# Transformer layer with three gated mixers, adaptive normalisation and feed-forward

A Trainium2 kernel in raw Bass, and a series of changes to it. Each change is traced through the code, then its result is given.

The kernel runs one layer over T = 512 tokens of width D = 1024: normalisation with conditioning, three mixers (`rw`, `hg`, `da`), gated merging, a feed-forward part and a final norm. SyncE streams weight panels into three `raw` slots; ScalarE and VectorE split each weight panel other than the `ada` ones into `whi` and `wlo` over two ring slots, and TensorE multiplies them into eight PSUM banks ordered by `bank_full` and `bank_free`. Most working buffers are placed by `at` at fixed kilobyte offsets of one arena, so several of them share bytes, and only semaphores order their reuse across engines. Pool loads `x` and several small inputs, copies the level masks from `lev_f32` (40 KB) into the uint8 tile `lev_mask`, and later fills `ARz`. Vector uses `lev_mask` as the predicate of `copy_predicated` in the `rw` and `hg` mixers.

## The inputs

The reference program's inputs, by name, type and shape:

~~~text
x: float32 [1, 512, 1024]
c: float32 [1, 1024]
positions: int32 [1, 512]
ada_w: float32 [1, 1024, 6144]
ada_b: float32 [1, 6144]
norm_mix_w: float32 [1, 1024]
norm_ffn_w: float32 [1, 1024]
w_in: float32 [1, 1024, 8448]
da_lambda: float32 [1, 4, 64]
da_subln_w: float32 [1, 128]
hg_lb: float32 [1, 512]
hg_norm_w: float32 [1, 128]
rw_mu: float32 [1, 1792]
rw_w0: float32 [1, 512]
rw_w2: float32 [1, 64, 512]
rw_a0: float32 [1, 512]
rw_a2: float32 [1, 64, 512]
rw_g2: float32 [1, 128, 512]
rw_k_k: float32 [1, 512]
rw_k_a: float32 [1, 512]
rw_r_k: float32 [1, 8, 64]
rw_gn_w: float32 [1, 512]
rw_gn_b: float32 [1, 512]
rw_v0: float32 [0, 512]
rw_v1: float32 [0, 512, 32]
rw_v2: float32 [0, 32, 512]
w_branch_a: float32 [1, 512, 1024]
w_branch_b: float32 [1, 512, 1024]
w_branch_c: float32 [1, 512, 1024]
w_out: float32 [1, 1024, 1024]
ffn_w_in: float32 [1, 1024, 5632]
ffn_w_out: float32 [1, 2816, 1024]
final_norm_w: float32 [1024]
~~~

## The kernel

This version passes the check below. Parts that the changes do not touch are left out, as marked.

~~~python
from contextlib import ExitStack
import concourse.bass as bass
from concourse import mybir
F32 = mybir.dt.float32
F32R = mybir.dt.float32r
U8 = mybir.dt.uint8
I32 = mybir.dt.int32
ALU = mybir.AluOpType
ACT = mybir.ActivationFunctionType
AX_X = mybir.AxisListType.X
P = 128
D = 1024
T = 512
KC = D // P
TB = T // P
FFN = 2816
EPS = 1e-6
GN_EPS = 64e-5
DECAY = 0.6065306597126334
LAM_INIT = 0.2
TWO_PI = 6.283185307179586
TURN = (6.28125, 0.0019350051879882812, 3.0198680e-07)
ROUND = 12582912.0
LEVELS = 7
DA_Q, DA_K, DA_V, HG_F, HG_I, HG_Q, HG_G, RW_U, GATES = 0, 512, 1024, 1536, 2048, 2560, 3072, 3584, 5376
V_MU, V_W0, V_A0, V_KK, V_KA, V_RK, V_GNW, V_GNB, V_HGN, V_SUB, V_NM, V_NF, V_C, V_ADAB = (
    0, 14, 18, 22, 26, 30, 34, 38, 42, 43, 44, 52, 60, 68)
NVEC = 116
C_ID, C_PERM, C_ONES, C_BLK, C_MASK, C_MA, C_MB, C_LOW = 0, 128, 256, 384, 512, 1024, 1152, 1280
C_FREQ, C_EPS, C_GEPS, C_HPI, C_SEL, C_SELT = 1408, 1409, 1410, 1411, 1412, 1444
NCONST = C_SELT + 512
RAW = 3
RING = 2
BANKS = 8
SEMAPHORES = (
    "act", "angles", "c act", "constants in", "cos sin", "d hi", "d lo", "da hi", "da lo", "da out", "da p",
    "da rstd", "da sq", "down k", "dve", "ffn sig", "final rstd", "final weight in", "gate bias in",
    "h block", "h hi", "h lo", "hg -|z|", "hg e_b", "hg e_last", "hg e_left", "hg e_rel", "hg hi",
    "hg k_left", "hg key", "hg last", "hg left", "hg lev", "hg ln", "hg ls-z", "hg out", "hg rel",
    "hg rstd", "hg split", "hg sq", "hg state", "hidden", "lam dot", "lam exp", "lambda in", "lora in",
    "masks in", "masks", "max", "merged", "mg hi", "mg sum", "mg taken", "normed", "panel hi", "panel taken",
    "panel used", "pool", "positions in", "roped", "rw arz", "rw centred", "rw e_a", "rw e_bk", "rw e_r",
    "rw factor", "rw hi", "rw k_k", "rw kk2", "rw lora", "rw mixed", "rw norm", "rw out", "rw prev",
    "rw ready", "rw rkk", "rw rstd", "rw split", "rw sq", "rw ss", "rw state", "rw sums", "rw x", "stored",
    "u_prev zero", "vectors", "vectors in", "x again", "x in", "x1 ready", "x2 ready", "y ready",
)
def panel_stream(w_in, ada_w, wbr, w_out, f_in, f_out):
    def stationary(w, col, kc=KC):
        return w.rearrange("(k p) n -> p k n", p=P)[:, 0:kc, col:col + 256]
    def moving(w, half, col):
        return w.rearrange("(k p) n -> p k n", p=P)[:, 4 * half:4 * half + 4, col:col + 512]
    out = [("ada", stationary(ada_w, 256 * n)) for n in range(8)]
    mixers = [("w", stationary(w_in, RW_U + 256 * n)) for n in range(7)]
    mixers += [("w", stationary(w_in, base + 256 * n)) for base in (HG_F, HG_Q, HG_G) for n in range(2)]
    mixers += [("w", moving(w_in, half, HG_I)) for half in range(2)]
    mixers += [("w", stationary(w_in, DA_Q + 256 * n)) for n in range(4)]
    mixers += [("w", moving(w_in, half, DA_V)) for half in range(2)]
    late = [("ada", stationary(ada_w, 256 * n)) for n in range(8, 24)]
    for panel in mixers:
        out.append(panel)
        if late:
            out.append(late.pop(0))
# ... lines 63 to 73 left out
    def __init__(self):
        self.of, self.count, self.next, self.used = {}, [0] * BANKS, 0, BANKS
    def rotate(self, n):
        self.used, self.next = n, 0
    def add(self, *name, bank=None):
        if bank is None:
            bank = self.next
            self.next = (bank + 1) % self.used
        self.of[name] = (bank, self.count[bank])
        self.count[bank] += 1
def bank_plan():
# ... lines 85 to 91 left out
    def late_ada():
        if late:
            b.add("ada", late.pop(0))
# ... lines 95 to 102 left out
    for c in range(TB):
        for x in range(3):
            b.add("rw tok", c, x)
        for g in range(2):
            for hl in range(4):
                b.add("rw sc", c, g, hl)
            b.add("rw n", c, g)
        for i in range(1, LEVELS):
            for g in range(2):
                b.add("rw t", c, g, i)
            for g in range(2):
                if i < LEVELS - 1:
                    b.add("rw p", c, g, i)
                b.add("rw pt", c, g, i)
# ... lines 117 to 129 left out
    late_ada()
    for lev in range(LEVELS + 1):
        for c in range(TB):
            b.add("hg sc", lev, c)
    for c in range(TB):
        b.add("hg tok", c)
# ... lines 136 to 178 left out
def panel_ends():
    ends = [("bank", ("rw", 2 * n + 1)) for n in range(7)]
    ends += [("bank", ("hg", 2 * n + 1)) for n in range(6)]
    ends += [("panel used", 1), ("bank", ("hg v", TB - 1))]
    ends += [("bank", ("da", 2 * n + 1)) for n in range(4)]
    ends += [("panel used", 2), ("bank", ("da v", TB - 1))]
    for j in range(4):
        ends += [("bank", ("gate", j, g, 1)) for g in range(3)]
        ends += [("bank", ("branch", j, g, 1)) for g in range(3)]
    for n in range(2):
        ends += [("panel used", 3 + n), ("bank", ("out", n, TB - 1))]
    for j in range(FFN // 256):
        ends += [("bank", ("ffn", j, which, 1)) for which in range(2)]
    ends += [("down k", 2 * j + 2) for j in range(FFN // 256)]
    return ends
def build(nc, x, ada_w, w_in, wba, wbb, wbc, w_out, f_in, f_out, w2, a2, g2,
          vecs, consts, levels, gate_b, final_w, lam, positions, out):
    panels = panel_stream(w_in, ada_w, (wba, wbb, wbc), w_out, f_in, f_out)
    plan = bank_plan()
    with ExitStack() as ctx:
        def sb(name, shape, dt=F32):
            return ctx.enter_context(nc.sbuf_tensor(name, shape, dt))
# ... lines 201 to 205 left out
        cst = sb("cst", [P, NCONST])
        lev_mask = sb("lev_mask", [P, 2 * LEVELS + 1, P], U8)
        vrow = sb("vrow", [NVEC, P])
        vc = sb("vc", [P, NVEC])
        ca = sb("ca", [P, KC])
        small = sb("small", [P, 160])
        ada_cols = sb("ada_cols", [P, 48])
        gmul = sb("gmul", [P, 2, KC])
        gate_row = sb("gate_row", [P, 2, D])
        ada_acc = sb("ada_acc", [P, 2, 256])
        base = -(-nc.sbuf_base // 64) * 64
        size = (nc.sbuf_usable_end - base) // 64 * 64 - 64
        sb("arena_fence", [P, size // 4 - 16])
        def at(name, kb, shape, dt=F32):
            n = 2 if dt == U8 else 4
            for extent in shape[1:]:
                n *= extent
            assert kb * 1024 + n <= size, (name, kb + n / 1024, size / 1024)
            return nc.alloc_sbuf_tensor_at(name, shape, dt, offset=base + kb * 1024)
        x_in = at("x_in", 0, [P, TB, D])
        x_norm = at("x_norm", 16, [P, TB, D])
        h_tmp = at("h_tmp", 32, [P, 2, T])
        lev_f32 = at("lev_f32", 40, [P, 2 * LEVELS + 1, P])
        oc_hi = at("oc_hi", 0, [P, 4, T], F32R)
        oc_lo = at("oc_lo", 8, [P, 4, T], F32R)
        R = at("R", 16, [P, 4, T])
        K = at("K", 24, [P, 4, T])
        V = at("V", 32, [P, 4, T])
        A = at("A", 40, [P, 4, T])
        B = at("B", 48, [P, 4, T])
        gate_lo = at("gate_lo", 56, [P, T])
        bonus = at("bonus", 58, [8, T])
        lora_w = at("lora_w", 60, [P, 2, T])
        lora_in = at("lora_in", 64, [P, T])
        u_prev = at("u_prev", 66, [P, 2, T + 1])
        decay = at("decay", 71, [P, 4, T])
        cum = at("cum", 79, [P, 4, T])
        tmp = at("tmp", 87, [P, 4, T])
        ARz = at("ARz", 64, [P, 4, 2, 2, P])
        tok = at("tok", 72, [P, 3, T])
        SC = [at("sc0", 78, [P, 4, T]), at("sc1", 0, [P, 4, T])]
        X = at("X", 8, [P, 2, T])
        XT = at("XT", 12, [P, 2, T])
        LX = at("LX", 86, [P, 2, T])
        rhs_u = at("rhs_u", 90, [P, 2, 256])
        U = at("U", 92, [P, 2, 256])
        M = at("M", 94, [P, 4, 64])
# ... lines 253 to 256 left out
        Z = at("Z", 16, [P, 4, T])
# ... lines 258 to 264 left out
        ST = at("ST", 80, [P, TB, 4, P])
# ... lines 266 to 282 left out
        mg_lo = at("mg_lo", 76, [P, KC, T], F32R)
        mg = at("mg", 92, [P, 2, T])
        mg_tmp = at("mg_tmp", 96, [P, T])
        x1 = at("x1", 0, [P, TB, D])
# ... lines 287 to 294 left out
        psum = [ctx.enter_context(nc.psum_tensor(f"bank{b}", [P, T], F32)) for b in range(BANKS)]
        bank_full = [ctx.enter_context(nc.semaphore(f"bank{b}_full")) for b in range(BANKS)]
        bank_free = [ctx.enter_context(nc.semaphore(f"bank{b}_free")) for b in range(BANKS)]
        raw_loaded = [ctx.enter_context(nc.semaphore(f"raw{s}_loaded")) for s in range(RAW)]
        sems = {name: ctx.enter_context(nc.semaphore(name.replace(" ", "_"))) for name in SEMAPHORES}
        def full(eng, *use):
            bank, k = plan.of[use]
            eng.wait_ge(bank_full[bank], k + 1)
            return psum[bank]
        def bank_of(*use):
            return psum[plan.of[use][0]]
        class Line:
            def __init__(self, eng, own):
                self.eng, self.own, self.count = eng, own, {}
            def __call__(self, instruction, signals=None, frees=None):
                if frees is not None:
                    bank, k = plan.of[frees]
                    instruction.then_inc(bank_free[bank], 1)
                    self.eng.wait_ge(bank_free[bank], k + 1)
                    return
                name = signals or self.own
                self.count[name] = self.count.get(name, 0) + 1
                instruction.then_inc(sems[name], 1)
                self.eng.wait_ge(sems[name], self.count[name])
            def signal(self, name, n=1):
                self.count[name] = self.count.get(name, 0) + n
                self.eng.sem_inc(sems[name], n)
            def wait(self, name, count):
                self.eng.wait_ge(sems[name], count)
# ... lines 324 to 326 left out
        def slot_released(eng, m):
            kind, what = ends[m]
            if kind == "bank":
                full(eng, *what)
            else:
                eng.wait_ge(sems[kind], what)
        def loaded(eng, n):
            eng.wait_ge(raw_loaded[n % RAW], 16 * (n // RAW + 1))
            a, cols = panels[n][1].shape[1:]
            return raw[:, n % RAW, 0:a * cols]
        def bcast(ap, *shape):
            return ap.to_broadcast(list(shape))
        def blocks(tile):
            return tile[:, :, :].rearrange("p a (b t) -> p (a b) t", t=P)
        ident = cst[:, C_ID:C_ID + P]
        ones = cst[:, C_ONES:C_ONES + P]
        pair_ones = cst[:, C_BLK:C_BLK + P]
        SS, RSTD, OM_MU, OM_KA, BREF, BLAST, FAC, HLAST, MX, NB, SUM, RS, LR, NLAM, SUBW = (
            0, 4, 8, 22, 26, 42, 58, 74, 90, 92, 94, 96, 98, 100, 101)
        def col(k, n=1):
            return small[:, k:k + n]
        def blk16(k):
            return small[:, k:k + 16]
        block = ctx.enter_context(nc.Block())
        @block.sync
        def _(sp):
            sp.dma_start(vrow[:, :], vecs).then_inc(sems["vectors in"], 16)
            sp.dma_start(cst[:, :], consts).then_inc(sems["constants in"], 16)
            for n, (kind, src) in enumerate(panels):
                if n >= RAW:
                    sp.wait_ge(sems["panel taken"], n - RAW + 1)
                a, cols = src.shape[1:]
                dst = raw[:, n % RAW, 0:a * cols].rearrange("p (a n) -> p a n", a=a)
                sp.dma_start(dst, src).then_inc(raw_loaded[n % RAW], 16)
        @block.gpsimd
        def _(pool):
            pool.dma_start(x_in[:, :, :], x.rearrange("(b p) d -> p b d", p=P)).then_inc(sems["x in"], 16)
            pool.dma_start(lev_f32[:, :, :], levels.rearrange("p (l c) -> p l c", c=P)).then_inc(sems["masks in"], 16)
            for g in range(2):
                pool.dma_start(gate_row[:, g, :], gate_b[3 * D * g + 2 * D:3 * D * g + 3 * D].rearrange(
                    "(a n) -> a n", a=1).to_broadcast([P, D])).then_inc(sems["gate bias in"], 16)
            pool.dma_start(lora_w[0:64, 0, :], w2).then_inc(sems["lora in"], 16)
            pool.dma_start(lora_w[64:128, 0, :], a2).then_inc(sems["lora in"], 16)
            pool.dma_start(lora_w[:, 1, :], g2).then_inc(sems["lora in"], 16)
            line = Line(pool, "pool")
            line.wait("masks in", 16)
            line(nc.gpsimd.tensor_copy(lev_mask[:, :, :], lev_f32[:, :, :]), "masks")
            line.wait("rw ready", 1)
            line(nc.gpsimd.memset(ARz[0:64, :, 1, :, :], 0.0))
            line(nc.gpsimd.memset(ARz[64:128, :, 0, :, :], 0.0))
            for c in range(TB):
                if c:
                    full(pool, "rw m", c - 1, 1)
                ts = slice(c * P, c * P + P)
                for par in range(2):
                    rows = slice(64 * par, 64 * par + 64)
                    line(nc.gpsimd.tensor_copy(ARz[rows, :, par, 0, :], A[rows, :, ts]), "rw arz")
                    line(nc.gpsimd.tensor_copy(ARz[rows, :, par, 1, :], R[rows, :, ts]), "rw arz")
            full(pool, "hg ss", 3)
            line.wait("hg split", 4)
            pool.dma_start(pos_i[:, :], positions.rearrange("(a n) -> a n", a=1).to_broadcast([P, T])
                           ).then_inc(sems["positions in"], 16)
            pool.dma_start(lam_in[:, :], lam.rearrange("(a n) -> a n", a=1).to_broadcast([P, 256])
                           ).then_inc(sems["lambda in"], 16)
            full(pool, "branch", 3, 2, 1)
            pool.dma_start(x1[:, :, :], x.rearrange("(b p) d -> p b d", p=P)).then_inc(sems["x again"], 16)
            line.wait("x1 ready", 2 * TB)
            pool.dma_start(final_row[:, :], final_w.rearrange("(a n) -> a n", a=1).to_broadcast([P, D])
                           ).then_inc(sems["final weight in"], 16)
            for tb in range(TB):
                line.wait("y ready", tb + 1)
                pool.dma_start(out[tb * P:tb * P + P, :], y[:, tb, :]).then_inc(sems["stored"], 16)
            line.wait("stored", 16 * TB)
        @block.scalar
        def _(act):
# ... lines 402 to 404 left out
            def split_hi():
                m = split_next[0]
                split_next[0] += 1
                if m >= len(weights):
                    return
                src = loaded(act, weights[m])
                if m >= RING:
                    slot_released(act, m - RING)
                line(do(whi[:, m % RING, 0:src.shape[1]], src, ACT.Copy), "panel hi")
            def norm(k, src, dst):
                for tb in range(TB):
# ... lines 416 to 420 left out
                for tb in range(TB):
                    line(do(dst[:, tb, :], src[:, tb, :], ACT.Copy, scale=col(RSTD + tb)), "normed")
                for kc in range(KC):
                    line.wait("h block", 8 * k + kc + 1)
                    tmp_ = (h_tmp2 if k else h_tmp)[:, kc % 2, :]
                    line(do(hhi[:, kc, :], tmp_, ACT.Copy), "h hi")
            line.wait("vectors", 1)
            line(do(ca[:, :], vc[:, V_C:V_C + KC], ACT.Silu), "c act")
# ... lines 429 to 462 left out
            for c in range(TB):
# ... lines 464 to 466 left out
                for g in range(2):
                    ps = full(act, "rw n", c, g)
                    line(do(LX[:, g, :], ps[:, :], ACT.Copy, scale=-1.0), frees=("rw n", c, g))
                for i in range(1, LEVELS):
                    for g in range(2):
                        ps = full(act, "rw t", c, g, i)
# ... lines 473 to 489 left out
            line.wait("rw out", 4)
            line(do(oc_hi[:, :, :], epi2[:, :, :], ACT.Copy), "rw hi")
            line.wait("rw split", 1)
            for n in range(6):
# ... lines 494 to 510 left out
            for i in range(LEVELS):
                line.wait("hg rel", i + 1)
                line(do(Z[:, :, :], Z[:, :, :], ACT.Abs))
                line(do(Z[:, :, :], Z[:, :, :], ACT.Exp, scale=-1.0), "hg e_rel")
            line.wait("hg lev", LEVELS)
            line(do(Z[:, :, :], Hb[:, :, :], ACT.Exp), "hg e_b")
            line.wait("hg left", 1)
# ... lines 518 to 549 left out
            for h in range(4):
                for i in range(TB):
                    n = (i + 1) * P
                    for m in range(2):
                        u = 2 * (4 * h + i) + m
                        line.wait("max", u + 1)
                        if u >= 4:
                            full(act, "da pt", *divmod(4 * h + i - 2, TB))
# ... lines 558 to 571 left out
                line.wait("da out", h + 1)
                line(do(oa_hi[:, h, :], att[:, :], ACT.Copy), "da hi")
            line.wait("da lo", 4)
            for j in range(4):
                for g in range(3):
                    split_hi()
                    for m in range(2):
                        ps = full(act, "gate", j, g, m)
                        if j and g == 0 and m == 0:
                            line.wait("mg taken", 6 * j)
                        line(do(sg[:, g, m, :], ps[:, :], ACT.Sigmoid), frees=("gate", j, g, m))
                for g in range(3):
                    split_hi()
                for m in range(2):
                    line.wait("mg sum", 2 * j + m + 1)
                    line(do(mg_hi[:, 2 * j + m, :], mg[:, m, :], ACT.Copy), "mg hi")
            for n in range(4):
                split_hi()
# ... lines 590 to 599 left out
            for j in range(FFN // 256):
                for k in range(2):
                    kk = 2 * j + k
                    if kk >= 2:
                        line.wait("down k", kk - 1)
                    line(do(d_hi[:, k, :], hid[:, kk, :], ACT.Copy), "d hi")
                split_hi()
            for tb in range(TB):
# ... lines 608 to 613 left out
        def _(dve):
            line = Line(dve, "dve")
            v = nc.vector
            stream_next, split_next, taken = [0], [0], [0]
            def tt(out_, a, b, op):
                return v.tensor_tensor(out_, a, b, op)
            def stt(out_, a, s_, b, op0, op1):
                return v.scalar_tensor_tensor(out=out_, in0=a, scalar=s_, in1=b, op0=op0, op1=op1)
            def ts(out_, a, s1, op0, s2=None, op1=None):
                if op1 is None:
                    return v.tensor_scalar(out_, a, s1, None, op0)
                return v.tensor_scalar(out_, a, s1, s2, op0, op1)
            def release(*use):
                dve.sem_inc(bank_free[plan.of[use][0]], 1)
            def ada_sum(n, i):
                src = loaded(dve, i).rearrange("p (k n) -> p k n", k=KC)
                acc = ada_acc[:, n % 2, :]
                if n >= 2:
                    full(dve, "ada", n - 2)
                line(ts(acc, src[:, 0, :], ca[:, 0:1], ALU.mult))
                for k in range(1, KC):
                    line(stt(acc, src[:, k, :], ca[:, k:k + 1], acc, ALU.mult, ALU.add),
                         "panel taken" if k == KC - 1 else None)
            def ada_out(n):
                ps = full(dve, "ada", n)
                section = n // 4
                if section in (2, 5):
                    row = gate_row[:, section // 3, (n % 4) * 256:(n % 4) * 256 + 256]
                    line(tt(row, ps[:, 0:256], row, ALU.add), frees=("ada", n))
                else:
                    line(tt(ada_cols[:, 2 * n:2 * n + 2], ps[:, 0:2], vc[:, V_ADAB + 2 * n:V_ADAB + 2 * n + 2],
                            ALU.add), frees=("ada", n))
            def take_panel():
                m = split_next[0]
                split_next[0] += 1
                if m >= len(weights):
                    return
                i = weights[m]
                src = loaded(dve, i)
                line.wait("panel hi", m + 1)
                n = src.shape[1]
                line(tt(wlo[:, m % RING, 0:n], src, whi[:, m % RING, 0:n].bitcast(F32), ALU.subtract), "panel taken")
                if i + 1 < len(panels) and panels[i + 1][0] == "ada":
                    ada_sum(8 + taken[0], i + 1)
                    taken[0] += 1
            def normed_blocks(k):
                line(stt(gmul[:, k, :], ada_cols[:, 24 * k + 8:24 * k + 16], 1.0,
                         vc[:, (V_NF if k else V_NM):(V_NF if k else V_NM) + KC], ALU.add, ALU.mult))
                for kc in range(KC):
                    ps = full(dve, "h", k, kc)
                    tmp_ = (h_tmp2 if k else h_tmp)[:, kc % 2, :]
                    line(ts(tmp_, ps[:, :], gmul[:, k, kc:kc + 1], ALU.mult,
                            ada_cols[:, 24 * k + kc:24 * k + kc + 1], ALU.add), frees=("h", k, kc))
                    line.signal("h block", 1)
                    line.wait("h hi", 8 * k + kc + 1)
                    line(tt(hlo[:, kc, :], tmp_, hhi[:, kc, :].bitcast(F32), ALU.subtract), "h lo")
            ps = full(dve, "vectors")
            line(v.tensor_copy(vc[:, :], ps[:, 0:NVEC]), "vectors")
            release("vectors")
            line(ts(col(OM_MU, 14), vc[:, V_MU:V_MU + 14], -1.0, ALU.mult, 1.0, ALU.add))
            line(ts(col(OM_KA, 4), vc[:, V_KA:V_KA + 4], -1.0, ALU.mult, 1.0, ALU.add))
            line(ts(col(SUBW), vc[:, V_SUB:V_SUB + 1], 1.0 - LAM_INIT, ALU.mult))
            line(v.memset(u_prev[:, :, 0:1], 0.0), "u_prev zero")
            line.wait("c act", 1)
            dve.wait_ge(sems["gate bias in"], 32)
            for n in range(8):
                ada_sum(n, n)
                if n:
                    ada_out(n - 1)
            ada_out(7)
            take_panel()
            normed_blocks(0)
            line.wait("masks", 1)
            for n in range(7):
                take_panel()
                for b in (2 * n, 2 * n + 1):
                    line.wait("rw prev", b + 1)
                    ps = bank_of("rw", b)
                    dst = (R[:, b, :] if b < 4 else K[:, b - 4, :] if b < 8 else V[:, b - 8, :] if b < 12
                           else lora_in[:, :] if b == 12 else gate_lo[:, :])
                    line(stt(dst, ps[:, :], col(OM_MU + b), u_prev[:, b % 2, 0:T], ALU.mult, ALU.add), "rw mixed")
                    release("rw", b)
                ada_out(8 + n)
            for c in range(4):
                line(ts(A[:, c, :], K[:, c, :], vc[:, V_KK + c:V_KK + c + 1], ALU.mult),
                     "rw k_k" if c == 3 else None)
            for c in range(4):
                full(dve, "rw kk", c)
                line(ts(tmp[:, c, :], bank_of("rw kk", c)[:, :], 1e-24, ALU.max), frees=("rw kk", c))
            line.signal("rw ss", 4)
            line.wait("rw norm", 1)
            line(v.reciprocal(tmp[:, :, :], tmp[:, :, :]))
            line(tt(A[:, :, :], A[:, :, :], tmp[:, :, :], ALU.mult))
            for c in range(4):
# ... lines 708 to 715 left out
            for n in range(16):
                line(v.tensor_tensor_scan(blocks(cum)[:, n, :], ones, blocks(decay)[:, n, :], 0.0,
                                          ALU.mult, ALU.add))
            line(v.tensor_copy(blk16(BREF), blocks(cum)[:, :, 63]))
            line(v.tensor_copy(blk16(BLAST), blocks(cum)[:, :, P - 1]))
            line(tt(decay[:, :, :], cum[:, :, :], decay[:, :, :], ALU.subtract))
            middle = bcast(blk16(BREF).unsqueeze(2), P, 16, P)
            line(tt(blocks(decay), blocks(decay), middle, ALU.subtract))
            line(tt(blocks(cum), blocks(cum), middle, ALU.subtract))
            line(tt(blk16(FAC), blk16(BLAST), blk16(BREF), ALU.subtract))
            fac = blk16(FAC).rearrange("p (a c) -> p a c", c=TB)
            ref = blk16(BREF).rearrange("p (a c) -> p a c", c=TB)
            line(tt(fac[:, :, 0:TB - 1], fac[:, :, 0:TB - 1], ref[:, :, 1:TB], ALU.add), "rw sums")
            line.wait("rw e_r", 1)
            line(tt(R[:, :, :], R[:, :, :], tmp[:, :, :], ALU.mult))
            line.wait("rw e_a", 1)
            line(tt(A[:, :, :], A[:, :, :], decay[:, :, :], ALU.mult))
            line.wait("rw e_bk", 1)
            line(tt(B[:, :, :], B[:, :, :], cum[:, :, :], ALU.mult))
            line(tt(K[:, :, :], K[:, :, :], cum[:, :, :], ALU.mult))
            line.wait("rw factor", 1)
            line.wait("masks", 1)
            line(v.memset(M[:, :, :], 0.0), "rw state")
            line.signal("rw ready", 1)
            def four(ap):
                return ap.rearrange("p (h t) -> p h t", h=4)
            def lmask(i, upper):
                return bcast(lev_mask[:, 2 * i + upper, :].unsqueeze(1), P, 4, P)
            id4 = bcast(ident.unsqueeze(1), P, 4, P)
            for c in range(TB):
                for g in range(2):
                    for hl in range(4):
                        ps = full(dve, "rw sc", c, g, hl)
                        line(tt(SC[g][:, hl, :], ps[:, :], cst[:, C_MASK:C_MASK + T], ALU.mult),
                             frees=("rw sc", c, g, hl))
                for g in range(2):
                    bank, k = plan.of[("rw n", c, g)]
                    dve.wait_ge(bank_free[bank], k + 1)
                    line(v.tensor_copy(four(X[:, g, :]), id4))
                    line(v.tensor_copy(four(XT[:, g, :]), id4))
                    line(v.copy_predicated(four(XT[:, g, :]), lmask(0, 1), SC[g][:, :, 0:P]))
                    line(v.copy_predicated(four(X[:, g, :]), lmask(0, 0), four(LX[:, g, :])), "rw x")
                for i in range(1, LEVELS):
                    for g in range(2):
                        if i < LEVELS - 1:
                            ps = full(dve, "rw p", c, g, i)
                            line(v.copy_predicated(four(X[:, g, :]), lmask(i, 0), four(ps[:, :])),
# ... lines 763 to 793 left out
            line.signal("rw out", 4)
            line.wait("rw hi", 1)
            line(tt(oc_lo[:, :, :], epi2[:, :, :], oc_hi[:, :, :].bitcast(F32), ALU.subtract), "rw split")
            for n in range(6):
# ... lines 798 to 817 left out
            def halves(tile, s):
                return tile[:, :, :].rearrange("p a (n s) -> p (a n) s", s=2 * s)
            def rel(i):
                s = 1 << i
                hb = halves(Hb, s)
                line(tt(halves(Z, s), hb, bcast(hb[:, :, s - 1:s], P, 1024 // s, 2 * s), ALU.subtract), "hg rel")
            def gather(lev, mask):
                for c in range(TB):
                    ps = full(dve, "hg sc", lev, c)
                    line(v.copy_predicated(ST[:, c, :, :], bcast(mask.unsqueeze(1), P, 4, P), four(ps[:, :])),
                         frees=("hg sc", lev, c))
            for i in range(LEVELS):
                s = 1 << i
                rel(i)
                if i == 0:
                    line.wait("hg key", 1)
                    gather(0, lev_mask[:, 2 * LEVELS, :])
                else:
                    gather(i, lev_mask[:, 2 * (i - 1) + 1, :])
                line.wait("hg e_rel", i + 1)
                z, q, k = halves(Z, s), halves(Hq, s), halves(Hk, s)
                line(tt(halves(q_lev, s)[:, :, s:], q[:, :, s:], z[:, :, s:], ALU.mult))
                line(tt(halves(k_lev, s)[:, :, :s], k[:, :, :s], z[:, :, :s], ALU.mult), "hg lev")
            gather(LEVELS, lev_mask[:, 2 * LEVELS - 1, :])
            line.wait("hg e_b", 1)
            line(tt(Hq[:, :, :], Hq[:, :, :], Z[:, :, :], ALU.mult))
# ... lines 844 to 862 left out
            for h in range(4):
                line.wait("hg hi", h + 1)
                line(tt(ob_lo[:, h, :], q_lev[:, h, :], ob_hi[:, h, :].bitcast(F32), ALU.subtract), "hg split")
            for n in range(4):
# ... lines 867 to 900 left out
            for h in range(4):
# ... lines 902 to 915 left out
                line(stt(att[:, :], att[:, :], col(SUBW), att2[:, :], ALU.mult, ALU.mult), "da out")
                line.wait("da hi", h + 1)
                line(tt(oa_lo[:, h, :], att[:, :], oa_hi[:, h, :].bitcast(F32), ALU.subtract), "da lo")
            for j in range(4):
# ... lines 920 to 933 left out
                for m in range(2):
                    line.wait("mg hi", 2 * j + m + 1)
                    line(tt(mg_lo[:, 2 * j + m, :], mg[:, m, :], mg_hi[:, 2 * j + m, :].bitcast(F32),
                            ALU.subtract), "merged")
# ... lines 938 to 957 left out
            for j in range(FFN // 256):
                for k in range(2):
                    kk = 2 * j + k
                    line.wait("d hi", kk + 1)
                    line(tt(d_lo[:, k, :], hid[:, kk, :], d_hi[:, k, :].bitcast(F32), ALU.subtract), "d lo")
                take_panel()
# ... lines 964 to 973 left out
        def _(pe):
# ... lines 975 to 979 left out
            def begin(*use):
                bank, k = plan.of[use]
                assert k == started[bank], use
                started[bank] += 1
                if k:
                    pe.wait_ge(bank_free[bank], k)
                return psum[bank]
            def end(instruction, *use):
                instruction.then_inc(bank_full[plan.of[use][0]], 1)
            def mm(out_, lhsT, rhs, start=True, stop=True):
                return t.matmul(out_, lhsT, rhs, start=start, stop=stop, skip_group_check=True)
            def next_panel():
                m = m_next[0]
                m_next[0] += 1
                pe.wait_ge(sems["panel taken"], weights[m] + 1)
                return m % RING
            def split3(ps, w, x_, first, last):
                mm(ps, w[0], x_[0], first, False)
                mm(ps, w[0], x_[1], False, False)
                return mm(ps, w[1], x_[0], False, last)
            def stationary_unit(slot, m, xs, kcs, *use):
                ps = begin(*use)
                for k in range(kcs):
                    at_ = slice(256 * k + P * m, 256 * k + P * m + P)
                    last = split3(ps[:, :], (whi[:, slot, at_], wlo[:, slot, at_]),
                                  (xs[0][:, k, :], xs[1][:, k, :]), k == 0, k == kcs - 1)
                end(last, *use)
            def moving_units(xs, uses):
                tiles = [begin(*u) for u in uses]
                for half in range(2):
# ... lines 1010 to 1018 left out
                    if not half:
                        last.then_inc(sems["panel used"], 1)
            def ada(n):
                pe.wait_ge(sems["panel taken"], ada_at[n] + 1)
                ps = begin("ada", n)
                acc = ada_acc[:, n % 2, :]
                if n // 4 in (2, 5):
                    last = mm(ps[:, 0:256], ones, acc)
                else:
                    for m in range(2):
                        last = mm(ps[:, m:m + 1], acc[:, P * m:P * m + P], ones[:, 0:1])
                end(last, "ada", n)
            def late_ada():
                ada(ada_next[0])
                ada_next[0] += 1
            def transposes(k, src):
                pe.wait_ge(sems["normed"], TB * (k + 1))
                for kc in range(KC):
                    ps = begin("h", k, kc)
                    for tb in range(TB):
                        last = t.transpose(ps[:, tb * P:tb * P + P], src[:, tb, kc * P:kc * P + P], ident)
                    end(last, "h", k, kc)
            def wait(name, count):
                pe.wait_ge(sems[name], count)
# ... lines 1043 to 1074 left out
            for c in range(TB):
# ... lines 1076 to 1094 left out
                def heads(g):
                    return [(hl, slice(hl * P, hl * P + P)) for hl in range(4)]
                for i in range(1, LEVELS):
                    for g in range(2):
                        wait("rw x", 2 * LEVELS * c + 2 * (i - 1) + g + 1)
                        ps = begin("rw t", c, g, i)
                        for hl, at_ in heads(g):
# ... lines 1102 to 1128 left out
                for g in range(2):
                    wait("rw x", 2 * LEVELS * (c + 1) - 1 + g)
                    bank, k = plan.of[("rw r", c, g)]
                    pe.wait_ge(bank_free[bank], k + 1)
# ... lines 1133 to 1182 left out
            for lev in range(LEVELS + 1):
                if lev:
                    wait("hg lev", lev)
                q, k_ = (q_lev, k_lev) if lev else (Hq, Hk)
                for c in range(TB):
                    ps = begin("hg sc", lev, c)
                    for h in range(4):
                        last = mm(ps[:, h * P:h * P + P], k_[:, h, c * P:c * P + P], q[:, h, c * P:c * P + P])
                    end(last, "hg sc", lev, c)
            wait("hg k_left", 1)
            for c in range(TB):
# ... lines 1194 to 1259 left out
            for j in range(4):
# ... lines 1261 to 1264 left out
                for g in range(3):
                    slot = next_panel()
                    for m in range(2):
                        stationary_unit(slot, m, branches[g], 4, "branch", j, g, m)
            wait("merged", KC)
            for n in range(2):
                moving_units((mg_hi, mg_lo), [("out", n, tb) for tb in range(TB)])
# ... lines 1272 to 1294 left out
def constants():
    import numpy as np
    c = np.zeros((P, NCONST), np.float32)
    i = np.arange(P)
    c[:, C_ID:C_ID + P] = np.eye(P)
    for p in range(P):
        if p % 64 < 32:
            c[p + 32, C_PERM + p] = -1.0
        else:
            c[p - 32, C_PERM + p] = 1.0
    c[:, C_ONES:C_ONES + P] = 1.0
    c[:, C_BLK:C_BLK + P] = i[:, None] // 64 == i[None, :] // 64
    strict, incl = i[:, None] < i[None, :], i[:, None] <= i[None, :]
    for n, part in enumerate((-1.0 * strict, incl, strict, incl)):
        c[:, C_MASK + n * P:C_MASK + n * P + P] = part
    for row in (0, 64):
        c[row, C_MA:C_MA + 64] = 1.0
        c[row, C_MB + 64:C_MB + P] = -2.0 ** 100
    c[:, C_FREQ] = np.float32(10000.0) ** (-(2 * (i % 32)).astype(np.float32) / np.float32(64))
    c[:, C_EPS], c[:, C_GEPS], c[:, C_HPI] = EPS, GN_EPS, TWO_PI / 4
    for b in range(4):
        c[:, C_SEL + 8 * b + 2 * b] = i < 64
        c[:, C_SEL + 8 * b + 2 * b + 1] = i >= 64
        c[2 * b, C_SELT + P * b:C_SELT + P * b + 64] = 1.0
        c[2 * b + 1, C_SELT + P * b + 64:C_SELT + P * b + P] = 1.0
    lev = np.zeros((P, 2 * LEVELS + 1, P), np.float32)
    for n in range(LEVELS):
        s = 1 << n
        same = i[:, None] // (2 * s) == i[None, :] // (2 * s)
        upper = same & (i[:, None] % (2 * s) < s) & (i[None, :] % (2 * s) >= s)
        lev[:, 2 * n, :], lev[:, 2 * n + 1, :] = upper.T, upper
    lev[:, 2 * LEVELS, :] = np.eye(P)
    return c, lev.reshape(P, -1)
def kernel(**inputs):
    import numpy as np
    import concourse.bacc as bacc
    from concourse.bass_utils import run_bass_kernel_spmd
    a = {k: np.ascontiguousarray(v) for k, v in inputs.items()}
    names = ("rw_mu", "rw_w0", "rw_a0", "rw_k_k", "rw_k_a", "rw_r_k", "rw_gn_w", "rw_gn_b",
             "hg_norm_w", "da_subln_w", "norm_mix_w", "norm_ffn_w", "c", "ada_b")
    vecs = np.concatenate([a[n].reshape(-1, P) for n in names])
    consts, levels = constants()
    arrays = {
        "x": a["x"][0], "ada_w": a["ada_w"][0], "w_in": a["w_in"][0],
        "w_a": a["w_branch_a"][0], "w_b": a["w_branch_b"][0], "w_c": a["w_branch_c"][0],
        "w_out": a["w_out"][0], "f_in": a["ffn_w_in"][0], "f_out": a["ffn_w_out"][0],
        "w2": a["rw_w2"][0], "a2": a["rw_a2"][0], "g2": a["rw_g2"][0],
        "vecs": vecs, "consts": consts, "levels": levels,
        "gate_b": a["ada_b"][0], "final_w": a["final_norm_w"], "lam": a["da_lambda"].reshape(-1),
        "positions": a["positions"][0],
    }
    nc = bacc.Bacc("TRN2", target_bir_lowering=False, num_devices=1)
    aps = [nc.dram_tensor(f"in_{k}", v.shape, mybir.dt.from_np(v.dtype), kind="ExternalInput").ap()
           for k, v in arrays.items()]
    aps.append(nc.dram_tensor("out_x", (T, D), F32, kind="ExternalOutput").ap())
# ... lines 1350 to 1353 left out
~~~

## The check

Each version is built for the chip and then run in the instruction-level simulator with its race detector on. The run must end, and the outputs must be finite and agree with the reference within bounds. A version can fail by a data race (a PSUM bank conflict among them), a semaphore race, a deadlock, NaN or inf, wrong values, a read of memory that it has not written, or a refusal by the build. The simulator fills memory that was never written with NaN and refuses most reads of bytes that still belong to an earlier tile.

## Change 1, to the kernel above

~~~diff
--- before.py
+++ after.py
@@ -38,7 +38,7 @@
     "h block", "h hi", "h lo", "hg -|z|", "hg e_b", "hg e_last", "hg e_left", "hg e_rel", "hg hi",
     "hg k_left", "hg key", "hg last", "hg left", "hg lev", "hg ln", "hg ls-z", "hg out", "hg rel",
     "hg rstd", "hg split", "hg sq", "hg state", "hidden", "lam dot", "lam exp", "lambda in", "lora in",
-    "masks in", "masks", "max", "merged", "mg hi", "mg sum", "mg taken", "normed", "panel hi", "panel taken",
+    "masks in", "max", "merged", "mg hi", "mg sum", "mg taken", "normed", "panel hi", "panel taken",
     "panel used", "pool", "positions in", "roped", "rw arz", "rw centred", "rw e_a", "rw e_bk", "rw e_r",
     "rw factor", "rw hi", "rw k_k", "rw kk2", "rw lora", "rw mixed", "rw norm", "rw out", "rw prev",
     "rw ready", "rw rkk", "rw rstd", "rw split", "rw sq", "rw ss", "rw state", "rw sums", "rw x", "stored",
@@ -225,7 +225,6 @@
         x_in = at("x_in", 0, [P, TB, D])
         x_norm = at("x_norm", 16, [P, TB, D])
         h_tmp = at("h_tmp", 32, [P, 2, T])
-        lev_f32 = at("lev_f32", 40, [P, 2 * LEVELS + 1, P])
         oc_hi = at("oc_hi", 0, [P, 4, T], F32R)
         oc_lo = at("oc_lo", 8, [P, 4, T], F32R)
         R = at("R", 16, [P, 4, T])
@@ -361,7 +360,7 @@
         @block.gpsimd
         def _(pool):
             pool.dma_start(x_in[:, :, :], x.rearrange("(b p) d -> p b d", p=P)).then_inc(sems["x in"], 16)
-            pool.dma_start(lev_f32[:, :, :], levels.rearrange("p (l c) -> p l c", c=P)).then_inc(sems["masks in"], 16)
+            pool.dma_start(lev_mask[:, :, :], levels.rearrange("p (l c) -> p l c", c=P)).then_inc(sems["masks in"], 16)
             for g in range(2):
                 pool.dma_start(gate_row[:, g, :], gate_b[3 * D * g + 2 * D:3 * D * g + 3 * D].rearrange(
                     "(a n) -> a n", a=1).to_broadcast([P, D])).then_inc(sems["gate bias in"], 16)
@@ -369,8 +368,6 @@
             pool.dma_start(lora_w[64:128, 0, :], a2).then_inc(sems["lora in"], 16)
             pool.dma_start(lora_w[:, 1, :], g2).then_inc(sems["lora in"], 16)
             line = Line(pool, "pool")
-            line.wait("masks in", 16)
-            line(nc.gpsimd.tensor_copy(lev_mask[:, :, :], lev_f32[:, :, :]), "masks")
             line.wait("rw ready", 1)
             line(nc.gpsimd.memset(ARz[0:64, :, 1, :, :], 0.0))
             line(nc.gpsimd.memset(ARz[64:128, :, 0, :, :], 0.0))
@@ -683,7 +680,6 @@
             ada_out(7)
             take_panel()
             normed_blocks(0)
-            line.wait("masks", 1)
             for n in range(7):
                 take_panel()
                 for b in (2 * n, 2 * n + 1):
@@ -734,7 +730,7 @@
             line(tt(B[:, :, :], B[:, :, :], cum[:, :, :], ALU.mult))
             line(tt(K[:, :, :], K[:, :, :], cum[:, :, :], ALU.mult))
             line.wait("rw factor", 1)
-            line.wait("masks", 1)
+            dve.wait_ge(sems["masks in"], 16)
             line(v.memset(M[:, :, :], 0.0), "rw state")
             line.signal("rw ready", 1)
             def four(ap):
@@ -1317,7 +1313,7 @@
         c[:, C_SEL + 8 * b + 2 * b + 1] = i >= 64
         c[2 * b, C_SELT + P * b:C_SELT + P * b + 64] = 1.0
         c[2 * b + 1, C_SELT + P * b + 64:C_SELT + P * b + P] = 1.0
-    lev = np.zeros((P, 2 * LEVELS + 1, P), np.float32)
+    lev = np.zeros((P, 2 * LEVELS + 1, P), np.uint8)
     for n in range(LEVELS):
         s = 1 << n
         same = i[:, None] // (2 * s) == i[None, :] // (2 * s)
~~~

The change builds the level masks as uint8 on the host, loads them straight into `lev_mask`, and drops `lev_f32`, the Pool copy, the semaphore `masks` and its waits, adding one Vector wait on `masks in`. Two things are to be checked: whether the `levels` tensor and `lev_mask` agree in dtype and shape for the DMA, and whether every read of `lev_mask` follows the wait for 16 on `masks in`.

`constants()` now returns `lev` as `np.uint8`, reshaped to 128 by 1920, and `kernel` declares each input with `mybir.dt.from_np(v.dtype)`, so `levels` is a uint8 tensor. The rearrange with `c=P` gives 128 x 15 x 128, which is the shape of `lev_mask`, itself `U8`. The DMA moves 1920 bytes per partition and casts nothing. Booleans and `np.eye` stored in uint8 are 0 and 1, which serve as a predicate.

The DMA's full count on `masks in` is 16. `lev_mask` is read on Vector by `copy_predicated`, through `lmask` in the loop over `c` and through `gather`. `dve.wait_ge(sems["masks in"], 16)` stands ahead of both in Vector's stream, so the masks have landed.

The dropped early wait also kept Vector's writes of `A` (40 to 48 KB) behind Pool's read of `lev_f32` (40 to 47.5 KB). That read no longer exists, and `lev_mask` comes from `sb`, outside the arena. The one signal of `masks` and both printed waits on it leave together.

Verdict: it passes the check.

Result: the version passed the check.

## Change 2, to the kernel above

~~~diff
--- before.py
+++ after.py
@@ -683,7 +683,6 @@
             ada_out(7)
             take_panel()
             normed_blocks(0)
-            line.wait("masks", 1)
             for n in range(7):
                 take_panel()
                 for b in (2 * n, 2 * n + 1):
~~~

The change removes the Vector engine's wait on `masks` that stood between `normed_blocks(0)` and the loop over the mixer panels, and keeps the later one. Two things are to be checked: whether every read of `lev_mask` follows the remaining wait on `masks`, and whether the Pool copy has finished reading `lev_f32` before any engine writes a buffer that shares its arena bytes, such as `A`.

The remaining `line.wait("masks", 1)` follows `line.wait("rw factor", 1)`. The `copy_predicated` calls that use `lmask` and `gather` come later in Vector's stream, so every read of `lev_mask` still follows the Pool copy.

`lev_f32` lies at 40 KB and holds 15 x 128 x 4 = 7680 bytes per partition, so it covers 40 to 47.5 KB. `A` lies at 40 KB and covers 40 to 48 KB. Vector writes `A` with `line(ts(A[:, c, :], K[:, c, :], ...))` directly after the panel loop, well ahead of the remaining wait.

The copy's completion is announced only on `masks`. Pool's next line after the copy is `line.wait("rw ready", 1)`, which Vector signals after `A` is written, so no later Pool signal can cover it. The earlier `gate bias in` wait sees only DMAs that Pool issued before the copy. At `c = 0` Vector therefore overwrites the first 2 KB of `lev_f32` with nothing ordering it after Pool's read of the same bytes.

Verdict: it fails with a data race.

Result: the version failed with a data race.

~~~text
RaceCondition: Single-core race (core 0)
WRITE(A_58) without proper synchronization with prior op READ(lev_f32_52) which is Pool instruction #12, but this WRITE is only synchronized with Pool instructions through #4.
Prior Instruction I-344 :  PL TensorCopy wait:S[masks_in]>=16 out=[dt.uint8@lev_mask_set:[[1920, 128], [1, 1920]]] in=[dt.float32@lev_f32_52_set:[[1920, 128], [1, 1920]]]  update:S[masks]++1
Current Instruction I-2416 : DVE TensorScalarPtr wait:S[bank5_free]>=5 out=[dt.float32@A_58_set:[[2048, 128], [1, 512]]] in=[dt.float32@K_56_set:[[2048, 128], [1, 512]], dt.float32@vc_set+22:[[116, 128], [1, 1]]] op0=AluOpType.mult reverse0=False op1=AluOpType.bypass reverse1=False apply_transpose=False is_tensor_scalar_addr=False is_scalar_tensor_tensor=False is_tensor_tensor_scan=False negate_second_output=False  update:S[dve]++1
~~~

## Change 3, to the kernel above

~~~diff
--- before.py
+++ after.py
@@ -1317,7 +1317,7 @@
         c[:, C_SEL + 8 * b + 2 * b + 1] = i >= 64
         c[2 * b, C_SELT + P * b:C_SELT + P * b + 64] = 1.0
         c[2 * b + 1, C_SELT + P * b + 64:C_SELT + P * b + P] = 1.0
-    lev = np.zeros((P, 2 * LEVELS + 1, P), np.float32)
+    lev = np.zeros((P, 2 * LEVELS + 1, P), np.uint8)
     for n in range(LEVELS):
         s = 1 << n
         same = i[:, None] // (2 * s) == i[None, :] // (2 * s)
~~~

The change makes `constants()` build the level masks as uint8 instead of float32, while the DMA into `lev_f32` and the Pool copy into `lev_mask` stay as they are. Two things are to be checked: whether the DMA issued from Pool may convert a uint8 `levels` into the F32 `lev_f32`, and whether `lev_mask` receives the same zeros and ones after the Pool copy.

`kernel` declares `levels` with `mybir.dt.from_np(v.dtype)`, so the DRAM tensor is now uint8, 128 by 1920. The DMA into the F32 `lev_f32` is `pool.dma_start`, with both sides 128 x 15 x 128. The Trainium skill's page "DMA: Bandwidth & Descriptors" ties a cast during DMA to the software path, which is a DMA issued from GpSimd. This one is issued there, so it may convert.

The host values are booleans and `np.eye` stored in uint8, so each element is 0 or 1. The cast gives 0.0 or 1.0 exactly, filling all 7680 bytes per partition of `lev_f32`. Pool waits for 16 on `masks in`, the full count of that DMA, before `tensor_copy` turns these back into 0 and 1 in the `U8` tile `lev_mask`.

The order of everything else is untouched. The copy adds 1 to `masks`. Vector waits for it before the panel loop, hence before it writes `A` over the bytes of `lev_f32`, and again before the first `copy_predicated`.

Verdict: it passes the check.

Result: the version passed the check.

## Change 4, to the kernel above

~~~diff
--- before.py
+++ after.py
@@ -361,7 +361,7 @@
         @block.gpsimd
         def _(pool):
             pool.dma_start(x_in[:, :, :], x.rearrange("(b p) d -> p b d", p=P)).then_inc(sems["x in"], 16)
-            pool.dma_start(lev_f32[:, :, :], levels.rearrange("p (l c) -> p l c", c=P)).then_inc(sems["masks in"], 16)
+            pool.dma_start(lev_mask[:, :, :], levels.rearrange("p (l c) -> p l c", c=P)).then_inc(sems["masks in"], 16)
             for g in range(2):
                 pool.dma_start(gate_row[:, g, :], gate_b[3 * D * g + 2 * D:3 * D * g + 3 * D].rearrange(
                     "(a n) -> a n", a=1).to_broadcast([P, D])).then_inc(sems["gate bias in"], 16)
~~~

The change makes the Pool DMA of `levels` write `lev_mask` instead of `lev_f32`, and leaves the later Pool copy from `lev_f32` to `lev_mask` in place. Two things are to be checked: whether the DMA may convert float32 `levels` into the U8 `lev_mask`, and whether `lev_f32` holds the masks when `tensor_copy` reads it.

`levels` is still float32 on the host, and the DMA into the `U8` tile `lev_mask` is `pool.dma_start`. The Trainium skill's page "DMA: Bandwidth & Descriptors" allows a dtype cast in a DMA issued from GpSimd, so this transfer may convert. It fills `lev_mask` with 0 and 1 and adds 16 to `masks in`.

That count lets Pool pass `line.wait("masks in", 16)` and run `nc.gpsimd.tensor_copy(lev_mask[:, :, :], lev_f32[:, :, :])`. The copy reads 40 to 47.5 KB of the arena. The DMA was the one writer of `lev_f32`. Of the early buffers, `x_in` covers 0 to 16 KB, `x_norm` 16 to 32 and `h_tmp` 32 to 36, so none fills that range. `A` shares it, but Vector writes `A` only after `line.wait("masks", 1)`, which this very copy must satisfy.

Pool thus reads 15 x 128 float32 elements per partition that have never been written. The same copy would overwrite the good masks in `lev_mask` with whatever lay there, so a chip would be harmed too.

Verdict: it reads memory that it has not written, or goes out of bounds.

Result: the version read memory that it had not written, or went out of bounds.

~~~text
RuntimeError: Attempt to read data for sbuf tensor lev_f32_52 (id: 25) accessed memory that's uninitialized
~~~

## Change 5, on top of change 1

~~~diff
--- before.py
+++ after.py
@@ -1313,7 +1313,7 @@
         c[:, C_SEL + 8 * b + 2 * b + 1] = i >= 64
         c[2 * b, C_SELT + P * b:C_SELT + P * b + 64] = 1.0
         c[2 * b + 1, C_SELT + P * b + 64:C_SELT + P * b + P] = 1.0
-    lev = np.zeros((P, 2 * LEVELS + 1, P), np.uint8)
+    lev = np.zeros((P, 2 * LEVELS + 1, P), np.float32)
     for n in range(LEVELS):
         s = 1 << n
         same = i[:, None] // (2 * s) == i[None, :] // (2 * s)
~~~

The change makes `constants()` build the level masks as float32 again, while the Pool DMA still writes them directly into the U8 tile `lev_mask`. Two things are to be checked: whether a DMA issued from Pool may convert float32 `levels` into uint8 `lev_mask`, and whether the converted bytes are zero and nonzero exactly where the `copy_predicated` calls need them.

`lev` is float32 on the host, so `mybir.dt.from_np(v.dtype)` makes `levels` a float32 tensor of 128 by 1920, while `lev_mask` is `U8`, 128 x 15 x 128. The element counts agree and the dtypes differ. The transfer is `pool.dma_start`, and the Trainium skill's page "DMA: Bandwidth & Descriptors" ties a cast in flight to a DMA issued from GpSimd. The conversion is on the path that supports it.

Each element of `lev` comes from `np.zeros`, from the boolean arrays `upper` and `upper.T`, or from `np.eye(P)`. Every value is 0.0 or 1.0, and both convert to uint8 exactly, as 0 and 1. Each predicate is therefore nonzero exactly where the host set a one, in all 15 planes.

Timing is settled by the same count as in the version it starts from. The DMA adds 16 to `masks in`, and Vector's `dve.wait_ge(sems["masks in"], 16)` precedes the loop over `c` and the `gather` calls. No `lev_f32` exists for a later write of `A` to disturb.

Verdict: it passes the check.

Result: the version passed the check.
